# A change to a kernel

A Trainium2 kernel in Tile. Each change is traced through the code before it is run; then its result is given, and at the end why.

## The inputs

From the reference program:

~~~python
D_MODEL = 1024
BATCH = 1
SEQ = 512
DEPTH = 1
DN_HEADS = 8
DN_HEAD_DIM = 128
DN_DIM = DN_HEADS * DN_HEAD_DIM
DN_CHUNK = 64
CONV_WIDTH = 4
SGU_GROUPS = 8
SGU_GROUP_DIM = 128
SGU_DIM = SGU_GROUPS * SGU_GROUP_DIM
SGU_CHUNK = 128
N_GROUPS = 4
EXPERTS_PER_GROUP = 4
N_EXPERTS = N_GROUPS * EXPERTS_PER_GROUP
TOP_K_IN_GROUP = 2
EXPERT_FF = 256
DEEPNORM_ALPHA = (2.0 * DEPTH) ** 0.25
DEEPNORM_BETA = (8.0 * DEPTH) ** -0.25
LN_EPS = 1e-5
NORM_EPS = 1e-6
PROJ_SIZES = (3 * DN_DIM, DN_DIM, DN_HEADS, DN_HEADS, 2 * SGU_DIM, D_MODEL, D_MODEL)
PROJ_DIM = sum(PROJ_SIZES)
kernel_name = "hybrid_deltanet_sgu_hmoe_deepnorm"
_drawn_inputs = setup_inputs
def setup_inputs(seed: int = 0) -> dict:
    key = jax.random.key(seed)
    ks = jax.random.split(key, 24)
    f32 = jnp.float32
    nrm = lambda k, shape, scale: jax.random.normal(k, shape, f32) * scale
    dt = jnp.exp(jax.random.uniform(ks[4], (DEPTH, DN_HEADS), f32,
                                    minval=float(np.log(1e-3)), maxval=float(np.log(1e-1))))
    return {
        "x": nrm(ks[0], (BATCH, SEQ, D_MODEL), 1.0),
        "w_in": nrm(ks[1], (DEPTH, D_MODEL, PROJ_DIM), D_MODEL ** -0.5),
        "conv_w": nrm(ks[2], (DEPTH, CONV_WIDTH, 3 * DN_DIM), CONV_WIDTH ** -0.5),
        "a_log": jnp.log(jax.random.uniform(ks[3], (DEPTH, DN_HEADS), f32, minval=1.0, maxval=16.0)),
        "dt_bias": dt + jnp.log(-jnp.expm1(-dt)),
        "dn_norm_g": 1.0 + nrm(ks[5], (DEPTH, DN_HEAD_DIM), 0.1),
        "w_dn_out": nrm(ks[6], (DEPTH, DN_DIM, D_MODEL), DN_DIM ** -0.5),
        "sgu_ln_g": 1.0 + nrm(ks[7], (DEPTH, SGU_DIM), 0.1),
        "sgu_ln_b": nrm(ks[8], (DEPTH, SGU_DIM), 0.02),
        "spatial_w": nrm(ks[9], (DEPTH, SGU_GROUPS, SGU_CHUNK, SGU_CHUNK), 0.05),
        "spatial_b": 1.0 + nrm(ks[10], (DEPTH, SGU_GROUPS, SGU_CHUNK), 0.1),
        "w_sgu_out": nrm(ks[11], (DEPTH, SGU_DIM, D_MODEL), SGU_DIM ** -0.5),
        "w_out": nrm(ks[12], (DEPTH, D_MODEL, D_MODEL), D_MODEL ** -0.5 * DEEPNORM_BETA),
        "ln1_g": 1.0 + nrm(ks[13], (DEPTH, D_MODEL), 0.1),
        "ln1_b": nrm(ks[14], (DEPTH, D_MODEL), 0.02),
        "router_group_w": nrm(ks[15], (DEPTH, D_MODEL, N_GROUPS), D_MODEL ** -0.5),
        "router_group_b": nrm(ks[16], (DEPTH, N_GROUPS), 0.01),
        "router_expert_w": nrm(ks[17], (DEPTH, D_MODEL, N_EXPERTS), D_MODEL ** -0.5),
        "router_expert_b": nrm(ks[18], (DEPTH, N_EXPERTS), 0.01),
        "expert_w_gate": nrm(ks[19], (DEPTH, N_EXPERTS, D_MODEL, EXPERT_FF), D_MODEL ** -0.5),
        "expert_w_up": nrm(ks[20], (DEPTH, N_EXPERTS, D_MODEL, EXPERT_FF), D_MODEL ** -0.5),
        "expert_w_down": nrm(ks[21], (DEPTH, N_EXPERTS, EXPERT_FF, D_MODEL), EXPERT_FF ** -0.5 * DEEPNORM_BETA),
        "ln2_g": 1.0 + nrm(ks[22], (DEPTH, D_MODEL), 0.1),
        "ln2_b": nrm(ks[23], (DEPTH, D_MODEL), 0.02),
    }
def setup_inputs(seed=0):
    import zlib
    import numpy as np
    out = dict(_drawn_inputs(seed))
    spreads = {}
    factors = {'dn_norm_g': 2.798,
     'sgu_ln_g': 5.025,
     'sgu_ln_b': 45.889,
     'spatial_b': 2.847,
     'router_group_b': 26.886,
     'router_expert_b': 29.559,
     'ln2_b': 2.925}
    for name, (base, spread) in spreads.items():
        noise = np.random.default_rng([zlib.crc32(name.encode()), seed]).standard_normal(out[name].shape)
        drawn = base * np.exp(spread * noise) if base else spread * noise
        out[name] = __import__('jax').numpy.asarray(drawn.astype(out[name].dtype))
    for name, factor in factors.items():
        out[name] = (out[name] * factor).astype(out[name].dtype)
    return out
~~~

## The kernel

This version passes the check below. Parts that the changes do not touch are left out, as marked.

~~~python
import math
from contextlib import ExitStack
import numpy as np
import concourse.bass as bass
import concourse.tile as tile
from concourse import mybir
from concourse._compat import with_exitstack
F32 = mybir.dt.float32
F32R = mybir.dt.float32r
F16 = mybir.dt.float16
BF16 = mybir.dt.bfloat16
I32 = mybir.dt.int32
# ... lines 13 to 15 left out
D = 1024
S = 512
NT = 4
H = 8
KT = 8
NE = 16
FF = 256
ALPHA = 2.0 ** 0.25
LN_EPS = 1e-5
NORM_EPS = 1e-6
NEG = -1e30
CAP = 128
NBLK = S // CAP
COLS = {"q": 0, "k": 1024, "v": 2048, "z": 3072, "ab": 4096, "u": 4112, "vs": 5136, "gdn": 6160, "gsgu": 7184}
@with_exitstack
def body(ctx: ExitStack, tc: tile.TileContext, P: dict, out, dbg=None):
    nc = tc.nc
    dbg = dbg or {}
    V, A, G, T, SP = nc.vector, nc.scalar, nc.gpsimd, nc.tensor, nc.sync
    psA = ctx.enter_context(tc.tile_pool(name="psA", bufs=4, space=bass.MemoryType.PSUM))
    psB = ctx.enter_context(tc.tile_pool(name="psB", bufs=4, space=bass.MemoryType.PSUM))
    dram = ctx.enter_context(tc.tile_pool(name="dram", bufs=1, space=bass.MemoryType.DRAM))
# ... lines 38 to 40 left out
    first = nc.sbuf_base
# ... lines 42 to 52 left out
    def reg(kb, *shape, dt=F32):
        n = int(np.prod(shape))
        o = int(round(kb * 256))
        assert o + n <= n_all, (kb, shape)
        return shaped(place(o, n, dt), shape)
# ... lines 58 to 62 left out
    def pa():
        t = psA.tile([128, 512], F32, name="pa")
        return t
    def pb():
        t = psB.tile([128, 512], F32, name="pb")
        return t
    def v3(ap, b=128):
        return ap.rearrange("p (a b) -> p a b", b=b)
# ... lines 71 to 77 left out
    def cst(*shape, dt=F32, parts=128):
        ap, coff[0] = carve(coff[0], shape, dt, parts)
        return ap
    def temps(kb, limit_kb):
        o = [int(kb * 256)]
        def get(*shape, dt=F32, parts=128):
            ap, o[0] = carve(o[0], shape, dt, parts)
            assert o[0] <= limit_kb * 256, (kb, o)
            return ap
        return get
    et = temps(168, 184)
    jp = et(128, dt=I32)
    G.iota(jp, pattern=[[1, 128]], base=0, channel_multiplier=-1)
    ident = cst(128)
    V.tensor_scalar(ident, jp, 0.0, None, op0=ALU.is_equal)
    def bcast(src_ap, n):
        return bass.AP(tensor=src_ap.tensor, offset=src_ap.offset, ap=[[0, 128], [1, n]])
    def brow(al, src_ap, n):
        t = al(n)
        SP.dma_start(t, bcast(src_ap, n))
        return t
    XR = reg(104, NT, D)
    XHI = regr(0, KT, S)
    XLO = regr(16, KT, S)
    x_in = P["x"][0].rearrange("(i p) d -> p i d", p=128)
    for hh in range(2):
        for i in range(NT):
            SP.dma_start(XR[:, i, hh * 512:hh * 512 + 512], x_in[:, i, hh * 512:hh * 512 + 512])
    w_in = P["w_in"][0]
    K = tc.keep_in_program_order
# ... lines 108 to 110 left out
    def split(raw, lo, hi, eng=V, pin=lambda ins: ins):
        pin(A.activation(hi, raw, AF.Copy))
        pin(eng.tensor_tensor(lo, raw, f_(hi), ALU.subtract))
    def wfetch(src):
        i = wcnt[0]
        wcnt[0] += 1
        raw, lo = both(WRAW[i % 3], KT, 256)
        SP.dma_start(raw, src.rearrange("(k p) n -> p k n", p=128))
        return raw, lo, i
    def wload(src, eng=V, fetched=None):
        raw, lo, i = fetched or wfetch(src)
        hi = regr(WHI[i % 2], KT, 256)
        if fetched is None:
            split(raw, lo, hi, eng)
        else:
            for n in range(2):
                ks = slice(n * KT // 2, (n + 1) * KT // 2)
                split(raw[:, ks], lo[:, ks], hi[:, ks], eng, K)
        return hi, lo
    def wcol(name, cch):
        return w_in[:, COLS[name] + cch * 256:COLS[name] + (cch + 1) * 256]
    wab, wabl = both(183, KT, 16)
    wabh = et(KT, 16, dt=F32R)
    SP.dma_start(wab, w_in[:, COLS["ab"]:COLS["ab"] + 16].rearrange("(k p) n -> p k n", p=128))
    w_k0 = wfetch(wcol("k", 0))
    alog = brow(et, P["a_log"][0], 8)
    dtb = brow(et, P["dt_bias"][0], 8)
    rows = et(128)
    for o, nm in ((0, "conv_w"), (96, "sgu_ln_g"), (104, "sgu_ln_b"), (112, "ln1_g"), (120, "ln1_b")):
        v = P[nm][0]
        v = v.rearrange("j (n c) -> (j n) c", c=128) if nm == "conv_w" else v.rearrange("(n c) -> n c", c=128)
        SP.dma_start(rows[o:o + v.shape[0]], v)
    mixer_only = coff[0]
    ng_b = brow(cst, P["dn_norm_g"][0], 128)
    upper = et(128)
    V.tensor_scalar(upper, jp, 0.0, None, op0=ALU.is_ge)
    ones = cst(128)
    V.memset(ones, 1.0)
    def warm(n):
        p = pb()
        for _ in range(n):
            K(T.matmul(p[:, 0:128], ones, ones, start=True, stop=True))
    warm(8)
    for k in range(KT):
        p = pa()
        for i in range(NT):
            T.transpose(p[:, i * 128:(i + 1) * 128], XR[:, i, k * 128:(k + 1) * 128], ident)
# ... lines 158 to 167 stand in the diff
        for k in range(KT):
            mm3(p, whi[:, k, j * 128:(j + 1) * 128], wlo[:, k, j * 128:(j + 1) * 128],
                XHI[:, k, :] if rh is None else rh(k), XLO[:, k, :] if rl is None else rl(k),
                k == 0, k == KT - 1)
        return p
    def tok_tile(w, i, lh=None, ll=None):
        whi, wlo = w
        p = pa()
        ts = slice(i * 128, (i + 1) * 128)
        for k in range(KT):
            mm3(p[:, :256], (XHI if lh is None else lh)[:, k, ts], (XLO if ll is None else ll)[:, k, ts],
                whi[:, k, :], wlo[:, k, :], k == 0, k == KT - 1)
        return p[:, :256]
    HC = (H, NT)
    split(wab, wabl, wabh, V, K)
    w_k0 = wload(None, V, w_k0)
    p = pa()
    for k in range(KT):
        mm3(p[:16], wabh[:, k, :], wabl[:, k, :], XHI[:, k, :], XLO[:, k, :], k == 0, k == KT - 1)
    p2 = pb()
    T.transpose(p2[:, :128], rows, ident)
    A.activation(colT, p2[:, :128], AF.Copy)
    abT = et(S, parts=16)
    A.activation(abT, p[:16], AF.Copy)
    p = pb()
    pab = p[:, :64].rearrange("p (c a) -> p a c", a=16)
    for i in range(NT):
        T.transpose(p[:, i * 16:(i + 1) * 16], abT[:, i * 128:(i + 1) * 128], ident[:16, :16])
    B8 = lambda ap: ap[:, :, None].to_broadcast([128, H, NT])
    magic = cst(1, dt=I32)
    G.iota(magic, pattern=[[0, 1]], base=0x5f3759df, channel_multiplier=0)
    early = [coff[0]]
    beta = cst(*HC)
    A.activation(beta, pab[:, 8:16], AF.Sigmoid)
    sx, se, su, sl = (et(*HC) for _ in range(4))
    V.tensor_tensor(sx, pab[:, 0:8], B8(dtb), ALU.add)
    A.activation(se, sx, AF.Abs)
    A.activation(se, se, AF.Exp, scale=-1.0)
    V.tensor_scalar(su, se, 1.0, None, op0=ALU.add)
# ... lines 207 to 209 left out
    V.tensor_scalar(su, su, 1.0, None, op0=ALU.subtract)
    V.tensor_tensor(su, se, su, ALU.subtract)
    V.tensor_tensor(sl, sl, su, ALU.add)
    V.scalar_tensor_tensor(sl, sx, 0.0, sl, op0=ALU.max, op1=ALU.add)
# ... lines 214 to 217 left out
    p = pb()
    T.matmul(p[:, 0:32], upper, gfl, start=True, stop=True)
    T.matmul(p[:, 32:64], ones, gfl, start=True, stop=True)
# ... lines 221 to 223 left out
    ngc, nG, Gc, GL, kd = (cst(*HC) for _ in range(5))
# ... lines 225 to 228 left out
    V.tensor_tensor(kd, gl, gc, ALU.subtract)
    A.activation(kd, kd, AF.Exp)
    p = pb()
    T.transpose(p[:32, :128], gc.rearrange("p a b -> p (a b)"), ident)
    gcT = et(128, parts=32)
    V.tensor_copy(gcT, p[:32, :128])
    gcd = dram.tile([32, 128], F32, name="gcd")
    SP.dma_start(gcd, gcT)
    QK = reg(136, NT, H, 128)
    DM = QK
    for c in range(NT):
        src = bass.AP(tensor=gcd.tensor, offset=gcd.offset + c * 128, ap=[[0, 128], [NT * 128, H], [1, 128]])
        SP.dma_start(DM[:, c], src)
        G.affine_select(out=DM[:, c], in_=DM[:, c], compare_op=ALU.is_ge, fill=NEG, base=0, pattern=[[0, 8], [1, 128]],
# ... lines 243 to 260 left out
        A.activation(acc, p, AF.Copy, scale=wc(3))
# ... lines 262 to 269 left out
    for cch in range(4):
# ... lines 271 to 329 left out
    V.tensor_scalar(rs, rs, 0.5, None, op0=ALU.mult)
    for cch in range(4):
# ... lines 332 to 346 left out
    for cch in range(4):
# ... lines 348 to 361 left out
        at, xm = AT[:, c, hs], XM[:, c, hs]
# ... lines 363 to 395 left out
        for hh in range(2):
# ... lines 397 to 434 left out
    for cch in range(4):
# ... lines 436 to 444 left out
        V.tensor_scalar(yi, ti, 1, None, op0=ALU.logical_shift_right)
# ... lines 446 to 462 left out
        for hh in range(2):
# ... lines 464 to 470 left out
    for cch in range(4):
# ... lines 472 to 476 left out
    for cch in range(4):
# ... lines 478 to 485 left out
    G.affine_select(out=WSR, in_=WSR, compare_op=ALU.is_ge, fill=0.0, base=0, pattern=[[0, 8], [-1, 128]],
                    channel_multiplier=1)
    for hh in range(2):
# ... lines 489 to 493 left out
    for hh in range(2):
# ... lines 495 to 500 left out
    st, mv = cst(NT, 4, 6), cst(NT, 2)
    lnt, rst, lna, nmr = (cst(NT) for _ in range(4))
    def ln_part(ap, i, n, parts):
        w = D // parts
        V.bn_stats(st[:, i, n], ap[:, n * w:(n + 1) * w])
# ... lines 506 to 537 left out
    YHI = regr(104, 8, S)
    YLO = regr(152, 8, S)
    SIG = [reg(184, S), reg(186, S)]
    YT = [reg(188, S), reg(190, S)]
    HT = reg(120, NT, D)
    for i in range(NT):
        SP.dma_start(HT[:, i, :], x_in[:, i, :])
    for cch in range(4):
# ... lines 546 to 550 left out
        w2 = wload(P["w_dn_out"][0][:, cols])
        for j in range(2):
            p = chan_tile(w2, j, lambda k: OHI[:, :, k], lambda k: OLO[:, :, k])
            V.tensor_tensor(YT[j], p, SIG[j], ALU.mult)
        w3 = wload(wcol("gsgu", cch))
        for j in range(2):
            p = chan_tile(w3, j)
            A.activation(SIG[j], p, AF.Sigmoid)
        w4 = wload(P["w_sgu_out"][0][:, cols])
        for j in range(2):
            n = cch * 2 + j
            p = chan_tile(w4, j, lambda k: GHI[:, k], lambda k: UG[k][1])
            V.tensor_tensor(SIG[j], p, SIG[j], ALU.mult)
            G.tensor_tensor(YT[j], YT[j], SIG[j], ALU.add)
            A.activation(YHI[:, n], YT[j], AF.Copy)
            V.tensor_tensor(YLO[:, n], YT[j], f_(YHI[:, n]), ALU.subtract)
    GR_RAW = [0, 8, 16, 24, 72, 80, 88, 96, 136, 144, 168, 176, 104, 112, 64]
    GR_HI = [56, 32, 40, 48]
    order = []
    for e in range(NE + 1):
        if e < NE:
# ... lines 572 to 575 left out
    def eload(n):
        if n >= len(order):
            return
        e, part = order[n]
        kb = GR_RAW[n % len(GR_RAW)]
        if part < 2:
            raw, lo = both(kb, 4, 512)
            ks = slice(part * 512, part * 512 + 512)
            SP.dma_start(raw[:, :, 0:FF], P["expert_w_gate"][0][e][ks].rearrange("(k p) f -> p k f", p=128))
            SP.dma_start(raw[:, :, FF:512], P["expert_w_up"][0][e][ks].rearrange("(k p) f -> p k f", p=128))
        else:
            raw, lo = both(kb, 2, D)
            SP.dma_start(raw, P["expert_w_down"][0][e].rearrange("(k p) d -> p k d", p=128))
        raws[order[n]] = raw, lo
    def esplit(n, eng=None):
        if n >= len(order):
            return
        e, part = order[n]
        raw, lo = raws[order[n]]
        kb = GR_HI[n % len(GR_HI)]
        hi = regr(kb, 4, 512) if part < 2 else regr(kb, 2, D)
        ready[order[n]] = hi, lo
        halves = (slice(0, 2), slice(2, 4)) if part < 2 else (slice(0, 1), slice(1, 2))
        for s in halves:
            K(A.activation(hi[:, s], raw[:, s], AF.Copy))
        def rest(eng):
            for s in halves:
                K(eng.tensor_tensor(lo[:, s], raw[:, s], f_(hi[:, s]), ALU.subtract))
        if eng == "later":
            return rest
        rest(eng or (V if part < 2 or e > 13 else G))
    LNR = reg(184, 2, D)
    def ln_rows(gname, bname, dst):
        SP.dma_start(dst[:, 0], bcast(P[gname][0], D))
        SP.dma_start(dst[:, 1], bcast(P[bname][0], D))
    ln_rows("ln1_g", "ln1_b", LNR)
    wr = reg(192, KT, 20)
    SP.dma_start(wr[:, :, 0:4], P["router_group_w"][0].rearrange("(k p) n -> p k n", p=128))
    SP.dma_start(wr[:, :, 4:20], P["router_expert_w"][0].rearrange("(k p) n -> p k n", p=128))
    late = temps(early[0] / 256, early[1] / 256)
    rb = late(20)
    SP.dma_start(rb[:, 0:4], bcast(P["router_group_b"][0], 4))
    SP.dma_start(rb[:, 4:20], bcast(P["router_expert_b"][0], 16))
    wrs = late(2, 20)
    wrg = cst(KT, 20)
    V.tensor_tensor(wrg, wr, colT[:, 120:128, None].to_broadcast([128, KT, 20]), ALU.mult)
    V.tensor_reduce(wrs[:, 1], wrg.rearrange("p k n -> p n k"), axis=AX.X, op=ALU.add)
    V.tensor_tensor(wrg, wr, colT[:, 112:120, None].to_broadcast([128, KT, 20]), ALU.mult)
    V.tensor_reduce(wrs[:, 0], wrg.rearrange("p k n -> p n k"), axis=AX.X, op=ALU.add)
    p = pb()
    T.matmul(p[:, 0:40], ones, wrs, start=True, stop=True)
    gsb = late(2, 20)
# ... lines 628 to 651 stand in the diff
    ones_b = late(128, dt=BF16)
    V.memset(ones_b, 1.0)
    iof, irb, pid = late(16), late(128, dt=BF16), late(1)
    G.iota(iof, pattern=[[1, 16]], base=0, channel_multiplier=0, allow_small_or_imprecise_dtypes=True)
    G.iota(irb, pattern=[[1, 128]], base=0, channel_multiplier=0, allow_small_or_imprecise_dtypes=True)
    G.iota(pid, pattern=[[0, 1]], base=0, channel_multiplier=1, allow_small_or_imprecise_dtypes=True)
    below, places = late(4, 4), late(2, 4)
    G.iota(below, pattern=[[1, 4], [-1, 4]], base=0, channel_multiplier=0, allow_small_or_imprecise_dtypes=True)
    V.tensor_scalar(below, below, 0.0, None, op0=ALU.is_gt)
    G.iota(places, pattern=[[1, 2], [1, 4]], base=-3, channel_multiplier=0, allow_small_or_imprecise_dtypes=True)
    eps1 = late(1)
    G.memset(eps1, LN_EPS)
# ... lines 664 to 673 stand in the diff
        A.activation(b, b, AF.Identity, scale=rst[:, i:i + 1], bias=nmr[:, i:i + 1])
# ... lines 675 to 694 stand in the diff
        V.tensor_reduce(ra, cmp, axis=AX.X, op=ALU.add)
        V.tensor_reduce(rb_, cmp.rearrange("p g j k -> p g k j"), axis=AX.X, op=ALU.add)
        V.tensor_tensor(ra, ra, rb_, ALU.subtract)
# ... lines 698 to 754 stand in the diff
            esplit(nxt[0])
            nxt[0] += 1
    NL = 12
    sli, idx, gsl = cst(NT, 2, dt=I32), cst(16, dt=I32), cst(16)
    rke = cst(NE - NL, NT)
    rkv = rke.rearrange("p e i -> p i e")
    def rank_tokens(dst, ro):
        p = pb()
        for i in range(NT):
            for n in range(2):
                for m in range(2):
                    T.matmul(p[:, 0:16], ro[:, i, n], TE[:, i, n, m], start=i + n + m == 0,
                             stop=i == NT - 1 and n + m == 2)
        V.tensor_copy(dst, p[:, 0:16])
    rank_tokens(idx, RO)
    p = pb()
    for i in range(NT):
        T.matmul(p[:, 0:16], ones_b, EA[:, i], start=i == 0, stop=i == NT - 1)
    cmx = rt(1)
    V.tensor_reduce(cmx, p[:, 0:16], axis=AX.X, op=ALU.max)
    cmi = cst(1, dt=I32)
    V.tensor_copy(cmi, cmx)
    XG = [reg(o, D) for o in (184, 188, 192, 160, 164)]
    def gather(e):
        if e < NE:
            return G.indirect_dma_start(out=XG[e % 5], out_offset=None, in_=hD,
                                        in_offset=bass.IndirectOffsetOnAxis(ap=idx[:, e:e + 1], axis=0))
# ... lines 782 to 787 stand in the diff
    V.tensor_tensor(ge, lg[:, :, 0:4], gm[:, :, None].to_broadcast([128, NT, 4]), ALU.subtract)
    A.activation(ge, ge, AF.Exp)
    V.tensor_reduce(pg, ge, axis=AX.X, op=ALU.add)
    V.tensor_scalar(pg, pg, ALPHA, None, op0=ALU.mult)
    ml, e2, t1, eid, s32 = rt(NT, 2), rt(NT), rt(NT), cst(NT, 2), rt(NT, 2, 16)
    V.tensor_tensor(s32, EO, lg[:, :, None, 4:20].to_broadcast([128, NT, 2, 16]), ALU.mult)
    V.tensor_reduce(ml, s32, axis=AX.X, op=ALU.add)
    V.tensor_tensor(e2, ml[:, :, 1], ml[:, :, 0], ALU.subtract)
    A.activation(e2, e2, AF.Exp)
    V.scalar_tensor_tensor(t1, e2, 1.0, pg, op0=ALU.add, op1=ALU.mult)
    V.reciprocal(gt[:, :, 0], t1)
# ... lines 799 to 885 stand in the diff
    V.scalar_tensor_tensor(slf, eid, float(CAP), rk2, op0=ALU.mult, op1=ALU.add)
    V.scalar_tensor_tensor(slf, ovr, float(ZROW), slf, op0=ALU.mult, op1=ALU.add)
    V.tensor_scalar(sli, slf, float(ZROW), None, op0=ALU.min)
    rs4 = cst(NT, NE - NL, 2)
    V.tensor_tensor(rs4.rearrange("p i e n -> p i n e"), EO[:, :, :, NL:NE],
                    rk2[:, :, :, None].to_broadcast([128, NT, 2, NE - NL]), ALU.mult)
    V.tensor_reduce(rkv, rs4, axis=AX.X, op=ALU.add)
    V.scalar_tensor_tensor(rkv, EA[:, :, NL:NE], -1.0, rkv, op0=ALU.add, op1=ALU.add)
    XGH, XGL = regr(152, KT, 128), regr(156, KT, 128)
    SGB, FHH = cst(FF), cst(2, 128, dt=F32R)
    FHL = carve(mixer_only, (2, 128), F32R)[0]
    yD = dram.tile([ZROW + 1, D], F32, name="yD")
    Y_LAST = [(regr(o, D), regr(o + 4, D)) for o in (136, 144, 168, 176)]
    OHT = [regr(o, S) for o in (188, 190, 192, 194)]
    def turn(e, hh):
        if e >= NE:
            return
        p = pb()
        for u in range(4):
            k = hh * 4 + u
            K(T.transpose(p[:, u * 128:(u + 1) * 128], XG[e % 5][:, k * 128:(k + 1) * 128], ident))
        hs = slice(hh * 4, hh * 4 + 4)
        K(A.activation(XGH[:, hs], v3(p), AF.Copy))
        K(V.tensor_tensor(XGL[:, hs], v3(p), f_(XGH[:, hs]), ALU.subtract))
    pgu = {}
    used = [0]
    def kmm3(*args):
        K(T.matmul(args[0], args[1], args[3], start=args[5], stop=False))
        K(T.matmul(args[0], args[1], args[4], start=False, stop=False))
        K(T.matmul(args[0], args[2], args[3], start=False, stop=args[6]))
    def gate_up(e, part):
        if e >= NE:
            return
        if part == 0:
            pgu[e] = pa()
        wh, wl = ready[(e, part)]
        for k in range(4):
            kk = part * 4 + k
            kmm3(pgu[e], XGH[:, kk], XGL[:, kk], wh[:, k], wl[:, k], kk == 0, kk == KT - 1)
        used[0] += 1
        eload(used[0] - 1 + len(GR_RAW))
    def down(e, n):
        wh, wl = ready[(e, 2)]
        p = pa()
        ns = slice(n * 512, (n + 1) * 512)
        for f in range(2):
            kmm3(p, FHH[:, f], FHL[:, f], wh[:, f, ns], wl[:, f, ns], f == 0, f == 1)
        if n == 1:
            used[0] += 1
            eload(used[0] - 1 + len(GR_RAW))
        w_ = gsl[:, e:e + 1]
        yo = XG[(e + 2) % 5]
        if e >= NL:
            yh, yl = Y_LAST[e - NL]
            K(A.activation(yh[:, ns], p, AF.Copy, scale=w_))
            K(V.scalar_tensor_tensor(yl[:, ns], p, w_, f_(yh[:, ns]), op0=ALU.mult, op1=ALU.subtract))
        elif n == 0:
            K(V.tensor_scalar(yo[:, ns], p, w_, None, op0=ALU.mult))
        else:
            K(A.activation(yo[:, ns], p, AF.Copy, scale=w_))
            SP.dma_start(yD[e * CAP:(e + 1) * CAP], yo)
    def swiglu(e):
        if e < NE:
            K(A.activation(SGB, pgu[e][:, 0:FF], AF.Silu))
            K(V.tensor_tensor(SGB, SGB, pgu[e][:, FF:512], ALU.mult))
    acc = {}
    def rows_of_last(i, n, ms, pool=pb):
        if ms[0] == 0:
            acc[i, n] = pool()
        for m in ms:
            for y in Y_LAST[m]:
                K(T.matmul(acc[i, n], OHT[m][:, i * 128:(i + 1) * 128], y[:, n * 512:(n + 1) * 512],
                           start=m == 0 and y is Y_LAST[m][0], stop=m == NE - NL - 1 and y is Y_LAST[m][1]))
    EPS2 = LN_EPS / ALPHA ** 2
    eps2 = cst(1)
    G.memset(eps2, EPS2)
# ... lines 962 to 974 stand in the diff
    turn(1, 1)
    swiglu(0)
    splits()
    rkD = dram.tile([(NE - NL) * NT, 128], F32, name="rkD")
    p = pb()
    T.transpose(p[:(NE - NL) * NT, :128], rke.rearrange("p e i -> p (e i)"), ident)
    rkT = cst(128, parts=(NE - NL) * NT)
    A.activation(rkT, p[:(NE - NL) * NT, :128], AF.Copy)
    SP.dma_start(rkD, rkT)
    for e in range(NE):
        gate_up(e + 1, 0)
        if e < NE - 2:
            splits()
        p = pb()
        for f in range(2):
            K(T.transpose(p[:, f * 128:(f + 1) * 128], SGB[:, f * 128:(f + 1) * 128], ident))
        K(A.activation(FHH, v3(p[:, 0:256]), AF.Copy))
        K(V.tensor_tensor(FHL, v3(p[:, 0:256]), f_(FHH), ALU.subtract))
        turn(e + 2, 0)
        if e == NE - 1:
            rows_of_last(1, 0, (0, 1))
        gate_up(e + 1, 1)
        splits()
        turn(e + 2, 1)
        gather(e + 5)
        if e == NL - 2:
            OHR = reg(24, NE - NL, NT, 128)
            SP.dma_start(OHR, bass.AP(tensor=rkD.tensor, offset=rkD.offset,
                                      ap=[[0, 128], [NT * 128, NE - NL], [128, NT], [1, 128]]))
        swiglu(e + 1)
        splits()
        down(e, 0)
        down(e, 1)
        if e == NE - 2:
            rows_of_last(0, 0, (0, 1))
            rows_of_last(0, 1, (0, 1))
        if e == NL:
            YG = [[reg(o + 4 * n, D) for n in range(2)] for o in (72, 80, 88, 96)]
            for i in range(NT):
                for n in range(2):
                    K(G.indirect_dma_start(out=YG[i][n], out_offset=None, in_=yD,
                                           in_offset=bass.IndirectOffsetOnAxis(ap=sli[:, i, n:n + 1], axis=0)))
            for i in range(NT):
                for n in range(2):
                    K(G.tensor_tensor(HT[:, i], HT[:, i], YG[i][n], ALU.add))
        if e == NL:
            for m in range(NE - NL):
                K(V.tensor_scalar(OHT[m], OHR[:, m].rearrange("p i t -> p (i t)"), pid, None, op0=ALU.is_equal))
        if e == NE - 3:
            LNR2 = reg(160, 2, D)
            ln_rows("ln2_g", "ln2_b", LNR2)
    out_v = out.rearrange("b (i p) d -> p (b i) d", p=128)
    lsm, lnm, lss, lsd = cst(NT, 2), cst(NT), cst(NT), cst(NT)
    K(A.activation(lsd[:, 0:1], eps2, AF.Sqrt))
    JUNK = reg(32, NT, D)
    def total(i):
        for n in range(2):
            h_ = HT[:, i, n * 512:(n + 1) * 512]
            K(V.scalar_tensor_tensor(h_, acc[i, n], 1.0, h_, op0=ALU.mult, op1=ALU.add, accum_out=lsm[:, i, n:n + 1]))
        K(V.tensor_scalar(lnm[:, i:i + 1], lsm[:, i, 0:1], lsm[:, i, 1:2], -1.0 / D, op0=ALU.add, op1=ALU.mult))
        K(A.activation(JUNK[:, i], HT[:, i], AF.Square, bias=lnm[:, i:i + 1], accum_out=lss[:, i:i + 1]))
        K(A.activation(lsd[:, i:i + 1], lss[:, i:i + 1], AF.Sqrt, scale=1.0 / D, bias=eps2))
    def inv_std(i):
        c = slice(i, i + 1)
        K(V.tensor_scalar(lnt[:, c], lss[:, c], -0.5 / D, -0.5 * EPS2, op0=ALU.mult, op1=ALU.add))
        K(V.reciprocal(rst[:, c], lsd[:, c]))
        K(V.tensor_scalar(lna[:, c], rst[:, c], rst[:, c], lnt[:, c], op0=ALU.mult, op1=ALU.mult))
        K(V.tensor_scalar(rst[:, c], lna[:, c], 1.5, rst[:, c], op0=ALU.add, op1=ALU.mult))
        K(V.tensor_tensor(nmr[:, c], lnm[:, c], rst[:, c], ALU.mult))
    def half1(i, w):
        a = HT[:, i, 0:w]
        K(V.scalar_tensor_tensor(a, a, lnm[:, i:i + 1], LNR2[:, 0, 0:w], op0=ALU.add, op1=ALU.mult))
    def half2(i, w):
        a, b = HT[:, i, 0:w], HT[:, i, w:D]
        K(A.activation(b, b, AF.Identity, scale=rst[:, i:i + 1], bias=nmr[:, i:i + 1]))
        K(V.scalar_tensor_tensor(a, a, rst[:, i:i + 1], LNR2[:, 1, 0:w], op0=ALU.mult, op1=ALU.add))
        K(G.tensor_tensor(b, b, LNR2[:, 0, w:D], ALU.mult))
# ... lines 1052 to 1091 left out
~~~

## The check

Each version is built for the chip and then run in the instruction-level simulator with its race detector on. The run must end, and the outputs must be finite and agree with the reference within bounds. A version can fail by a data race, a semaphore race, a deadlock, NaN or inf, wrong values, a read of memory that it has not written, or a refusal by the build. The simulator fills memory that was never written with NaN and refuses most reads of bytes that still belong to an earlier tile. Tile gives a tile its slot at its first write; tiles of one tag take their slots in the order in which the code first writes them, while other ready work may be reordered; a deadlock over slots is found when the kernel is built. The race detector takes semaphore waits and drains, with what follows from them, as order. Queue order serves between TensorE's matmuls and transposes, except in the row-tile case below; on another engine it does not order a compute instruction's write after an earlier compute instruction's read, whatever the distance. It also counts as data races, when nothing orders them, two engines on one PSUM bank and 32-partition quadrant, reads included; two matmuls from different row tiles of one tiling mode into one bank and quadrant; and two Pool instructions in which different Q7 cores both read or both write the same 16 partitions, the cores being counted from each operand's start partition. A wait on an engine's compute instruction covers its earlier compute instructions. Most reads of SBUF or PSUM bytes last written under another tensor's name are refused, padding included.

## Change 1, to the kernel above

~~~diff
--- before.py
+++ after.py
@@ -158,10 +158,10 @@
         K(A.activation(XHI[:, k, :], p, AF.Copy))
         K(V.tensor_tensor(XLO[:, k, :], p, f_(XHI[:, k, :]), ALU.subtract))
     colT = cst(128)
-    def mm3(o, lh, ll, rh, rl, first, last):
-        T.matmul(o, lh, rh, start=first, stop=False)
-        T.matmul(o, lh, rl, start=False, stop=False)
-        T.matmul(o, ll, rh, start=False, stop=last)
+    def mm3(o, lh, ll, rh, rl, first, last, pin=lambda ins: ins):
+        pin(T.matmul(o, lh, rh, start=first, stop=False))
+        pin(T.matmul(o, lh, rl, start=False, stop=False))
+        pin(T.matmul(o, ll, rh, start=False, stop=last))
     def chan_tile(w, j, rh=None, rl=None):
         whi, wlo = w
         p = pa()
@@ -628,24 +628,33 @@
     V.tensor_copy(gsb[:, 0], p[:, 0:20])
     V.tensor_tensor(gsb[:, 1], p[:, 20:40], rb, ALU.add)
     wo = P["w_out"][0]
-    def out_tile(w, cch, i):
-        p = tok_tile(w, i, YHI, YLO)
-        hc = HT[:, i, cch * 256:(cch + 1) * 256]
-        V.scalar_tensor_tensor(hc, hc, ALPHA, p, op0=ALU.mult, op1=ALU.add)
-        ln_part(HT[:, i], i, cch, 4)
-    for cch in (0, 1):
-        w = wload(wo[:, cch * 256:(cch + 1) * 256])
-        for i in range(NT):
-            out_tile(w, cch, i)
-    w2 = wload(wo[:, 512:768])
-    w3 = wload(wo[:, 768:1024])
+    wq, po = {}, {}
+    def out_half(cch, i, hh):
+        whi, wlo = wq[cch]
+        if hh == 0:
+            po[cch, i] = pa()
+        p = po[cch, i][:, 0:256]
+        ts = slice(i * 128, (i + 1) * 128)
+        for k in range(hh * 4, hh * 4 + 4):
+            mm3(p, YHI[:, k, ts], YLO[:, k, ts], whi[:, k], wlo[:, k], k == 0, k == KT - 1, K)
+        if hh == 1:
+            hc = HT[:, i, cch * 256:(cch + 1) * 256]
+            V.scalar_tensor_tensor(hc, hc, ALPHA, p, op0=ALU.mult, op1=ALU.add)
+            ln_part(HT[:, i], i, cch, 4)
+    for cch in range(4):
+        wq[cch] = wload(wo[:, cch * 256:(cch + 1) * 256])
+        if cch < 2:
+            for i in range(NT):
+                for hh in range(2):
+                    out_half(cch, i, hh)
     for n in range(12):
         eload(n)
     hD = dram.tile([S, D], F32, name="hD")
     lg = late(NT, 20)
     lgT = late(128, parts=20)
     lgb = late(20)
-    jp2 = late(128, dt=I32)
+    rt = temps(48, 54)
+    jp2 = rt(128, dt=I32)
     G.iota(jp2, pattern=[[1, 128]], base=0, channel_multiplier=-1)
     upper_s = late(128, dt=BF16)
     V.tensor_scalar(upper_s, jp2, 0.0, None, op0=ALU.is_gt)
@@ -664,10 +673,9 @@
     lns = late(NT)
     A.activation(lns[:, 0:1], eps1, AF.Sqrt)
     PT = [reg(192 + n, 2, 128) for n in range(4)]
-    rt = temps(48, 54)
     RO = reg(54, NT, 2, 128, dt=BF16)
     EO, EA, rk2 = cst(NT, 2, 16), cst(NT, 16, dt=BF16), cst(NT, 2)
-    TE = rt(NT, 2, 2, 16, dt=BF16)
+    TE = late(NT, 2, 2, 16, dt=BF16)
     cmp, ra, rb_, oh2, s16 = rt(5, 4, 4), rt(5, 4), rt(5, 4), rt(2, 5, 4), rt(16)
     def normalize(i, w):
         a, b = HT[:, i, 0:w], HT[:, i, w:D]
@@ -675,20 +683,49 @@
         G.tensor_tensor(b, b, LNR[:, 0, w:D], ALU.mult)
         G.tensor_tensor(b, b, LNR[:, 1, w:D], ALU.add)
         V.scalar_tensor_tensor(a, a, rst[:, i:i + 1], LNR[:, 1, 0:w], op0=ALU.mult, op1=ALU.add)
-    def logits_part(i, cch, plg):
+    ptc, plg, ptl = [0], {}, {}
+    def transposes(i, cch):
         p = pb()
         for u in range(2):
             k = cch * 2 + u
-            T.transpose(p[:, u * 128:(u + 1) * 128], HT[:, i, k * 128:(k + 1) * 128], ident)
-        A.activation(PT[cch], v3(p[:, 0:256]), AF.Copy)
+            K(T.transpose(p[:, u * 128:(u + 1) * 128], HT[:, i, k * 128:(k + 1) * 128], ident))
+        ptl[i, cch] = PT[ptc[0] % 4]
+        ptc[0] += 1
+        A.activation(ptl[i, cch], v3(p[:, 0:256]), AF.Copy)
+    def logits_part(i, cch):
+        if cch == 0:
+            plg[i] = pa()
         for u in range(2):
             k = cch * 2 + u
-            T.matmul(plg[:20, :128], wrg[:, k, :], PT[cch][:, u], start=k == 0, stop=k == KT - 1)
+            K(T.matmul(plg[i][:20, :128], wrg[:, k, :], ptl[i, cch][:, u], start=k == 0, stop=k == KT - 1))
+        if cch == 3:
+            A.activation(lgT, plg[i][:20, :128], AF.Copy)
     def rank_one_hot(ro, rk, i):
         for n in range(2):
             V.tensor_scalar(ro[:, i, n], irb, rk[:, i, n:n + 1], None, op0=ALU.is_equal)
-    def route(i):
-        lj = lg[:, i].rearrange("p (g j) -> p g j", j=4)
+    def finish(i):
+        w = 384 if i < NT - 1 else 704
+        plt = pb()
+        K(T.transpose(plt[:, :20], lgT, ident[:20, :20]))
+        c = slice(i, i + 1)
+        V.bn_aggr(mv[:, i], st[:, i, 0:4])
+        A.activation(lns[:, c], mv[:, i, 1:2], AF.Sqrt, bias=eps1)
+        V.tensor_scalar(lnt[:, c], mv[:, i, 1:2], -0.5, -0.5 * LN_EPS, op0=ALU.mult, op1=ALU.add)
+        a, b = HT[:, i, 0:w], HT[:, i, w:D]
+        V.scalar_tensor_tensor(a, a, mv[:, i, 0:1], LNR[:, 0, 0:w], op0=ALU.subtract, op1=ALU.mult)
+        V.reciprocal(rst[:, c], lns[:, c])
+        V.tensor_scalar(lna[:, c], rst[:, c], rst[:, c], lnt[:, c], op0=ALU.mult, op1=ALU.mult)
+        V.tensor_scalar(rst[:, c], lna[:, c], 1.5, rst[:, c], op0=ALU.add, op1=ALU.mult)
+        V.scalar_tensor_tensor(nmr[:, c], mv[:, i, 0:1], -1.0, rst[:, c], op0=ALU.mult, op1=ALU.mult)
+        A.activation(b, b, AF.Identity, scale=rst[:, i:i + 1], bias=nmr[:, i:i + 1])
+        G.tensor_tensor(b, b, LNR[:, 0, w:D], ALU.mult)
+        G.tensor_tensor(b, b, LNR[:, 1, w:D], ALU.add)
+        V.scalar_tensor_tensor(a, a, rst[:, i:i + 1], LNR[:, 1, 0:w], op0=ALU.mult, op1=ALU.add)
+        stored[i] = SP.dma_start(hD[i * 128:(i + 1) * 128], HT[:, i])
+        V.scalar_tensor_tensor(lgb, gsb[:, 0], nmr[:, i:i + 1], gsb[:, 1], op0=ALU.mult, op1=ALU.add)
+        V.scalar_tensor_tensor(lg[:, i], plt[:, :20], rst[:, i:i + 1], lgb, op0=ALU.mult, op1=ALU.add)
+        gj = lambda ap: ap.rearrange("p (g j) -> p g j", j=4)
+        lj = gj(lg[:, i])
         full = [128, 5, 4, 4]
         V.tensor_tensor(cmp, lj[:, :, None, :].to_broadcast(full), lj[:, :, :, None].to_broadcast(full), ALU.is_ge)
         V.tensor_tensor(cmp, cmp, below[:, None].to_broadcast(full), ALU.mult)
@@ -698,57 +735,31 @@
         V.tensor_tensor(oh2, ra[:, None].to_broadcast([128, 2, 5, 4]),
                         places[:, :, None].to_broadcast([128, 2, 5, 4]), ALU.is_le)
         goh = oh2[:, 0, 0, :, None].to_broadcast([128, 4, 4])
-        gj = lambda ap: ap.rearrange("p (g j) -> p g j", j=4)
         V.tensor_tensor(gj(EA[:, i]), oh2[:, 1, 1:5], goh, ALU.mult)
         V.tensor_tensor(gj(EO[:, i, 0]), oh2[:, 0, 1:5], goh, ALU.mult)
         V.tensor_tensor(EO[:, i, 1], EA[:, i], EO[:, i, 0], ALU.subtract)
+    def ranks(i):
         p = pb()
         for m in range(i + 1):
-            T.matmul(p[:, 0:16], upper_s if m == i else ones_b, EA[:, m], start=m == 0, stop=m == i)
+            K(T.matmul(p[:, 0:16], upper_s if m == i else ones_b, EA[:, m], start=m == 0, stop=m == i))
         for n in range(2):
             V.scalar_tensor_tensor(s16, EO[:, i, n], 1.0, p[:, 0:16], op0=ALU.mult, op1=ALU.mult,
                                    accum_out=rk2[:, i, n:n + 1])
+        rank_one_hot(RO, rk2, i)
         V.tensor_scalar(TE[:, i, :, 0], EO[:, i], float(128 * i), None, op0=ALU.mult)
         V.tensor_scalar(TE[:, i, :, 1], EO[:, i], pid, None, op0=ALU.mult)
-        rank_one_hot(RO, rk2, i)
-    def finish(i, plg):
-        w = 640
-        A.activation(lgT, plg[:20, :128], AF.Copy)
-        p = pb()
-        T.transpose(p[:, :20], lgT, ident[:20, :20])
-        c = slice(i, i + 1)
-        V.bn_aggr(mv[:, i], st[:, i, 0:4])
-        A.activation(lns[:, c], mv[:, i, 1:2], AF.Sqrt, bias=eps1)
-        V.tensor_scalar(lnt[:, c], mv[:, i, 1:2], -0.5, -0.5 * LN_EPS, op0=ALU.mult, op1=ALU.add)
-        a = HT[:, i, 0:w]
-        V.scalar_tensor_tensor(a, a, mv[:, i, 0:1], LNR[:, 0, 0:w], op0=ALU.subtract, op1=ALU.mult)
-        V.reciprocal(rst[:, c], lns[:, c])
-        V.tensor_scalar(lna[:, c], rst[:, c], rst[:, c], lnt[:, c], op0=ALU.mult, op1=ALU.mult)
-        V.tensor_scalar(rst[:, c], lna[:, c], 1.5, rst[:, c], op0=ALU.add, op1=ALU.mult)
-        V.scalar_tensor_tensor(nmr[:, c], mv[:, i, 0:1], -1.0, rst[:, c], op0=ALU.mult, op1=ALU.mult)
-        normalize(i, w)
-        SP.dma_start(hD[i * 128:(i + 1) * 128], HT[:, i])
-        V.scalar_tensor_tensor(lgb, gsb[:, 0], nmr[:, i:i + 1], gsb[:, 1], op0=ALU.mult, op1=ALU.add)
-        V.scalar_tensor_tensor(lg[:, i], p[:, :20], rst[:, i:i + 1], lgb, op0=ALU.mult, op1=ALU.add)
-        route(i)
-    later = []
-    for i in (0, 1):
-        out_tile(w2, 2, i)
-    for i in range(NT):
-        if i == 2:
-            out_tile(w2, 2, 2)
-            out_tile(w2, 2, 3)
-        if i == 3:
-            esplit(0, V)
-        plg = pb()
-        for cch in range(3):
-            logits_part(i, cch, plg)
-        out_tile(w3, 3, i)
-        logits_part(i, 3, plg)
-        finish(i, plg)
-    for n in range(12, len(GR_RAW)):
-        eload(n)
-    later = esplit(1, "later")
+    stored = {}
+    for step in """c20a c20b c21a t00 c21b l00 t01 c22a l01 t02 c22b l02 t10 c30a l10 t11 c30b l11 t12 c31a t03 l12
+                   c31b l03 t20 c32a f0 t13 l20 t21 c32b l13 l21 t22 c23a f1 t23 l22 r0 c23b l23 t30 c33a f2 l30 t31
+                   r1 c33b l31 t32 l32 t33 r2 l33 f3 r3""".split():
+        kind, v = step[0], [int(x) for x in step[1:3] if x.isdigit()]
+        if kind == "c":
+            out_half(v[0], v[1], int(step[3] == "b"))
+        else:
+            {"t": transposes, "l": logits_part, "f": finish, "r": ranks}[kind](*v)
+    eload(12)
+    with tc.issue_after(stored[NT - 1].ins):
+        eload(13)
     nxt = [2]
     def splits(n=1):
         for _ in range(n):
@@ -782,6 +793,8 @@
     gather(0)
     second = gather(1)
     warm(8)
+    esplit(0, V)
+    later = esplit(1, "later")
     gt = cst(NT, 2)
     ge, pg, gm = rt(NT, 4), rt(NT), rt(NT)
     V.tensor_reduce(gm, lg[:, :, 0:4], axis=AX.X, op=ALU.max)
@@ -799,87 +812,12 @@
     V.tensor_tensor(gt[:, :, 1], gt[:, :, 0], e2, ALU.mult)
     V.tensor_tensor(s32, EO, iof[:, None, None, :].to_broadcast([128, NT, 2, 16]), ALU.mult)
     V.tensor_reduce(eid, s32, axis=AX.X, op=ALU.add)
-    yO = dram.tile([(NBLK - 1) * NE * CAP, D], F32, name="yO")
-    iD = dram.tile([NE * (NBLK - 1), CAP, 1], I32, name="iD")
-    with tc.issue_after(second.ins):
-        most = nc.values_load(cmi[0:1, 0:1], min_val=0, max_val=S,
-                              skip_runtime_bounds_check_because="a count of tokens")
-    gto = cst(NT, 2)
-    with tc.If(most > CAP):
-        OW, OX, OXT, OY = reg(40, 2048), reg(160, D), reg(164, KT, 128), reg(160, D)
-        OS, OFT = reg(164, FF), reg(165, FF)
-        ORO = reg(164, NT, 2, 128, dt=BF16)
-        oidx, ork, oi = cst(NBLK - 1, 16, dt=I32), cst(NT, 2), cst(1, dt=I32)
-        V.tensor_scalar(gto, rk2, float(CAP), None, op0=ALU.is_ge)
-        V.tensor_tensor(gto, gt, gto, ALU.mult)
-        for b in range(1, NBLK):
-            V.tensor_scalar(ork, rk2, float(CAP * b), None, op0=ALU.subtract)
-            for i in range(NT):
-                rank_one_hot(ORO, ork, i)
-            rank_tokens(oidx[:, b - 1], ORO)
-            SP.dma_start(iD.rearrange("(e b) p o -> p b (e o)", b=NBLK - 1)[:, b - 1], oidx[:, b - 1])
-        with tc.For_i(0, NE, 1) as eo:
-            wex = lambda nm, r: P[nm][0][bass.ds(eo, 1)].rearrange("o (k p) f -> p (o k) f", p=128)[:, r]
-            for b in range(1, NBLK):
-                SP.dma_start(oi, iD[bass.ds(eo * (NBLK - 1) + (b - 1), 1)].rearrange("b p o -> p (b o)"))
-                G.indirect_dma_start(out=OX, out_offset=None, in_=hD,
-                                     in_offset=bass.IndirectOffsetOnAxis(ap=oi[:, 0:1], axis=0))
-                for hh in range(2):
-                    p = pb()
-                    for u in range(4):
-                        k = hh * 4 + u
-                        T.transpose(p[:, u * 128:(u + 1) * 128], OX[:, k * 128:(k + 1) * 128], ident)
-                    V.tensor_copy(OXT[:, hh * 4:hh * 4 + 4], v3(p))
-                p = pa()
-                OGU = OW.rearrange("p (k f) -> p k f", f=512)
-                for hh in range(2):
-                    ks = slice(hh * 4, hh * 4 + 4)
-                    SP.dma_start(OGU[:, :, 0:FF], wex("expert_w_gate", ks))
-                    SP.dma_start(OGU[:, :, FF:512], wex("expert_w_up", ks))
-                    for k in range(4):
-                        T.matmul(p, OXT[:, hh * 4 + k], OGU[:, k], start=hh + k == 0, stop=hh * 4 + k == KT - 1)
-                A.activation(OS, p[:, 0:FF], AF.Silu)
-                V.tensor_tensor(OS, OS, p[:, FF:512], ALU.mult)
-                p = pb()
-                for f in range(2):
-                    T.transpose(p[:, f * 128:(f + 1) * 128], OS[:, f * 128:(f + 1) * 128], ident)
-                V.tensor_copy(OFT, p[:, 0:256])
-                OD = OW.rearrange("p (k d) -> p k d", d=D)
-                SP.dma_start(OD, wex("expert_w_down", slice(0, 2)))
-                for n in range(2):
-                    p = pa()
-                    ns = slice(n * 512, (n + 1) * 512)
-                    for f in range(2):
-                        T.matmul(p, OFT[:, f * 128:(f + 1) * 128], OD[:, f, ns], start=f == 0, stop=f == 1)
-                    V.tensor_copy(OY[:, ns], p)
-                SP.dma_start(yO[bass.ds(eo * ((NBLK - 1) * CAP) + (b - 1) * CAP, CAP)], OY)
-        osl, oslf = cst(NT, 2, dt=I32), cst(NT, 2)
-        V.tensor_scalar(oslf, rk2, float(-CAP), 0.0, op0=ALU.add, op1=ALU.max)
-        V.scalar_tensor_tensor(oslf, eid, float((NBLK - 1) * CAP), oslf, op0=ALU.mult, op1=ALU.add)
-        V.tensor_copy(osl, oslf)
-        for i in range(NT):
-            for n in range(2):
-                G.indirect_dma_start(out=OX, out_offset=None, in_=yO,
-                                     in_offset=bass.IndirectOffsetOnAxis(ap=osl[:, i, n:n + 1], axis=0))
-                V.scalar_tensor_tensor(HT[:, i], OX, gto[:, i, n:n + 1], HT[:, i], op0=ALU.mult, op1=ALU.add)
-    A.activation(gto[:, 0, 0:1], ones[:, 0:1], AF.Copy)
-    warm(3)
-    later2 = esplit(2, "later")
-    nxt[0] = 3
     GE, GB = cst(NT, 2, 16), cst(NT, 2, 3, 16, dt=BF16)
     V.tensor_tensor(GE, EO, gt[:, :, :, None].to_broadcast([128, NT, 2, 16]), ALU.mult)
     for n in range(3):
         V.tensor_copy(GB[:, :, :, n], GE)
         if n < 2:
             V.tensor_tensor(GE, GE, GB[:, :, :, n], ALU.subtract)
-    p = pb()
-    for i in range(NT):
-        for n in range(2):
-            T.matmul(p[:, 0:48], RO[:, i, n], GB[:, i, n].rearrange("p a b -> p (a b)"),
-                     start=i + n == 0, stop=i == NT - 1 and n == 1)
-    V.tensor_copy(gsl, p[:, 0:16])
-    V.tensor_tensor(gsl, gsl, p[:, 16:32], ALU.add)
-    V.tensor_tensor(gsl, gsl, p[:, 32:48], ALU.add)
     ZROW = NL * CAP
     slf, ovr = cst(NT, 2), cst(NT, 2)
     V.tensor_scalar(ovr, rk2, float(CAP), None, op0=ALU.is_ge)
@@ -962,13 +900,87 @@
     G.memset(SGB[0:1], 0.0)
     for n in range(4):
         SP.dma_start(yD[ZROW:ZROW + 1, n * 256:(n + 1) * 256], SGB[0:1])
-    for e in range(2, 5):
-        gather(e)
+    gather(2)
     turn(0, 0)
     turn(0, 1)
     later(V)
-    later2(V)
     gate_up(0, 0)
+    p = pb()
+    for i in range(NT):
+        for n in range(2):
+            T.matmul(p[:, 0:48], RO[:, i, n], GB[:, i, n].rearrange("p a b -> p (a b)"),
+                     start=i + n == 0, stop=i == NT - 1 and n == 1)
+    V.tensor_copy(gsl, p[:, 0:16])
+    V.tensor_tensor(gsl, gsl, p[:, 16:32], ALU.add)
+    V.tensor_tensor(gsl, gsl, p[:, 32:48], ALU.add)
+    yO = dram.tile([(NBLK - 1) * NE * CAP, D], F32, name="yO")
+    iD = dram.tile([NE * (NBLK - 1), CAP, 1], I32, name="iD")
+    with tc.issue_after(second.ins):
+        most = nc.values_load(cmi[0:1, 0:1], min_val=0, max_val=S,
+                              skip_runtime_bounds_check_because="a count of tokens")
+    gto = cst(NT, 2)
+    with tc.If(most > CAP):
+        OW, OX, OXT, OY = reg(40, 2048), reg(160, D), reg(164, KT, 128), reg(160, D)
+        OS, OFT = reg(164, FF), reg(165, FF)
+        ORO = reg(164, NT, 2, 128, dt=BF16)
+        oidx, ork, oi = cst(NBLK - 1, 16, dt=I32), cst(NT, 2), cst(1, dt=I32)
+        V.tensor_scalar(gto, rk2, float(CAP), None, op0=ALU.is_ge)
+        V.tensor_tensor(gto, gt, gto, ALU.mult)
+        for b in range(1, NBLK):
+            V.tensor_scalar(ork, rk2, float(CAP * b), None, op0=ALU.subtract)
+            for i in range(NT):
+                rank_one_hot(ORO, ork, i)
+            rank_tokens(oidx[:, b - 1], ORO)
+            SP.dma_start(iD.rearrange("(e b) p o -> p b (e o)", b=NBLK - 1)[:, b - 1], oidx[:, b - 1])
+        with tc.For_i(0, NE, 1) as eo:
+            wex = lambda nm, r: P[nm][0][bass.ds(eo, 1)].rearrange("o (k p) f -> p (o k) f", p=128)[:, r]
+            for b in range(1, NBLK):
+                SP.dma_start(oi, iD[bass.ds(eo * (NBLK - 1) + (b - 1), 1)].rearrange("b p o -> p (b o)"))
+                G.indirect_dma_start(out=OX, out_offset=None, in_=hD,
+                                     in_offset=bass.IndirectOffsetOnAxis(ap=oi[:, 0:1], axis=0))
+                for hh in range(2):
+                    p = pb()
+                    for u in range(4):
+                        k = hh * 4 + u
+                        T.transpose(p[:, u * 128:(u + 1) * 128], OX[:, k * 128:(k + 1) * 128], ident)
+                    V.tensor_copy(OXT[:, hh * 4:hh * 4 + 4], v3(p))
+                p = pa()
+                OGU = OW.rearrange("p (k f) -> p k f", f=512)
+                for hh in range(2):
+                    ks = slice(hh * 4, hh * 4 + 4)
+                    SP.dma_start(OGU[:, :, 0:FF], wex("expert_w_gate", ks))
+                    SP.dma_start(OGU[:, :, FF:512], wex("expert_w_up", ks))
+                    for k in range(4):
+                        T.matmul(p, OXT[:, hh * 4 + k], OGU[:, k], start=hh + k == 0, stop=hh * 4 + k == KT - 1)
+                A.activation(OS, p[:, 0:FF], AF.Silu)
+                V.tensor_tensor(OS, OS, p[:, FF:512], ALU.mult)
+                p = pb()
+                for f in range(2):
+                    T.transpose(p[:, f * 128:(f + 1) * 128], OS[:, f * 128:(f + 1) * 128], ident)
+                V.tensor_copy(OFT, p[:, 0:256])
+                OD = OW.rearrange("p (k d) -> p k d", d=D)
+                SP.dma_start(OD, wex("expert_w_down", slice(0, 2)))
+                for n in range(2):
+                    p = pa()
+                    ns = slice(n * 512, (n + 1) * 512)
+                    for f in range(2):
+                        T.matmul(p, OFT[:, f * 128:(f + 1) * 128], OD[:, f, ns], start=f == 0, stop=f == 1)
+                    V.tensor_copy(OY[:, ns], p)
+                SP.dma_start(yO[bass.ds(eo * ((NBLK - 1) * CAP) + (b - 1) * CAP, CAP)], OY)
+        osl, oslf = cst(NT, 2, dt=I32), cst(NT, 2)
+        V.tensor_scalar(oslf, rk2, float(-CAP), 0.0, op0=ALU.add, op1=ALU.max)
+        V.scalar_tensor_tensor(oslf, eid, float((NBLK - 1) * CAP), oslf, op0=ALU.mult, op1=ALU.add)
+        V.tensor_copy(osl, oslf)
+        for i in range(NT):
+            for n in range(2):
+                G.indirect_dma_start(out=OX, out_offset=None, in_=yO,
+                                     in_offset=bass.IndirectOffsetOnAxis(ap=osl[:, i, n:n + 1], axis=0))
+                V.scalar_tensor_tensor(HT[:, i], OX, gto[:, i, n:n + 1], HT[:, i], op0=ALU.mult, op1=ALU.add)
+    A.activation(gto[:, 0, 0:1], ones[:, 0:1], AF.Silu)
+    for e in range(3, 5):
+        gather(e)
+    splits()
+    eload(14)
     turn(1, 0)
     splits()
     gate_up(0, 1)
~~~

### Trace

1. Hunks in order.
- `mm3` gains a `pin` argument.
- `out_tile` becomes `out_half`: one `pa` tile per (cch, i), eight k-steps in two halves, matmuls pinned by `K`.
- `rt = temps(48, 54)` moves up; `jp2` goes from `late` to `rt`.
- `TE` goes from `rt` to `late`.
- `logits_part` splits into `transposes` (tag `pb`, ring `PT[ptc % 4]`) and `logits_part` (`plg` now of tag `pa`, copy to `lgT`). `finish` absorbs `normalize` and routing, `w` is 384 or 704.
- `ranks` is new; a step string drives the order; `eload(12)`, `eload(13)` follow.
- `esplit(0)` and `esplit(1)` move after the first two gathers.
- The `If` block, `warm(3)`, `later2` and the `gsl` matmuls leave their place.
- `gsl` and the `If` reappear after `gate_up(0, 0)`; `gather(3)`, `gather(4)`, `splits()`, `eload(14)` follow.

2. Weights and parsing. The four `wload` calls keep their old order: `wq[2]` overwrites `WHI[i % 2]` after the cch 0 tiles, `wq[3]` after the cch 1 tiles. "c20a" gives v = [2, 0] and hh = 0; "f0" gives [0]. `start` is `k == 0` in half a, `stop` is `k == 7` in half b. The string holds both halves of c20 to c23 and c30 to c33. `stored` is bound before the first `finish` call.

3. Does each transpose read finished, unnormalised `HT`? Columns of cch 0 and 1 are done before the string. t02 follows c20b, t12 c21b, t03 c30b, t13 c31b, t22 c22b, t23 c32b, t32 c23b, t33 c33b. f0 follows t03, f1 t13, f2 t23, f3 t33, so normalisation comes after all four transposes of its tile. `bn_aggr(mv[:, i], st[:, i, 0:4])` finds four `bn_stats` each time: for i = 2 these are the two early ones, c22b and c32b.

4. `PT` ring. Slots in order: t00 0, t01 1, t02 2, t10 3, t11 0, t12 1, t03 2, t20 3, t13 0, t21 1, t22 2, t23 3, t30 0, t31 1, t32 2, t33 3. Is a slot rewritten before its reader? l00 precedes t11, l01 t12, l02 t03, l10 t20, l11 t13, l12 t21, l03 t22, l20 t23, l13 t30, l21 t31, l22 t32, l23 t33. Every reader stands ahead of the rewrite.

5. Single buffer `lgT`. Writes and reads alternate: l03, f0, l13, f1, l23, f2, l33, f3. Each `plt` transpose gets its own tile's logits, and each accumulation runs k = 0 to 7 in order.

6. `pa` slots, four. Live tiles: at c22a, plg0 and c22 (c21 ends at c21b). At c30a, plg0, plg1, c30. At c31a, plg0, plg1, c31, since c30b released c30. l03 frees plg0. At l20, plg1, c32, plg2. At c23a, plg2 and c23. At l30, c33 and plg3. The peak is 3. Would strict rotation deadlock, c31 being the fourth tile after plg0 while l03 is pinned behind c31a? Tile takes slots from a free pool, and the slots of c22 and c30 are released by VectorE instructions traced earlier, so c31 is served. Interleaved groups live in separate tiles, hence separate banks. The Trainium skill, "PSUM — Partial Sum Buffer", says a first matmul clears written-bits only in its own bank, so plg0 and plg1 survive their neighbours' starts.

7. `pb` slots. A transpose tile ends at its ScalarE copy, `plt` at the `lg` line of the same `finish`, the `ranks` tile at its two accumulating reads. In traced order each closes inside its own step, well under four.

8. `ranks(i)` reads `EA[:, 0..i]` and `EO[:, i]`. r0 stands after f1, r1 after f2, r2 after f2, r3 after f3, so all are written. `RO`, `rk2` and both `m` planes of `TE` are written for i = 0 to 3 before `rank_tokens(idx, RO)`. The split 384 + 640 or 704 + 320 covers 1024 columns with the same operations as `normalize`.

9. Swap of `jp2` and `TE`. `jp2` is 128 × 4 = 512 bytes; `TE` is 4·2·2·16 × 2 = 512 bytes; both regions keep their totals up to alignment. Does the iota at 48 KiB hit live data? `YHI` is 104–120, `YLO` 152–168, `HT` 120–136, and no `GR_RAW` entry covers 48. `WRAW` and `WHI` are left out. The old `route(0)` wrote `TE` at those same bytes before `out_tile(w3, 3, 1)` and `out_tile(w2, 2, 2)` and gave right values, so the last two weight sets are not there. `upper_s` reads `jp2` right after its write.

10. Expert loads and splits. `eload(12)` at 104 and `eload(13)` at 112 overwrite `YHI` after c33b, its last reader. `esplit(0)` writes 56–64 and `esplit(1)` 32–40, clear of `rt` and of `RO` at 54–56. `later(V)` still precedes `gate_up(0, 1)`. Formerly `esplit(2)` ran and `nxt` was set to 3; now `nxt` stays 2 and the added `splits()` runs `esplit(2)` and leaves 3, the same count at `turn(1, 0)`. `gate_up(0, 0)` issues `eload(15)` into 0–8 after its matmuls read that raw. `eload(14)` into 64 comes before any `esplit(14)` looks up `raws`.

11. Moved `gsl` block. It reads `RO` and `GB`. `esplit(3)` overwrites 48–56 only at the `splits()` after `turn(1, 0)`, later in program order. `gsl` is first read in `down(0, 0)`.

12. Moved `If`, taken or not. It writes `OW` at 40–48, which is `GR_HI[2]`; `esplit(2)` now follows it. It writes 160–168, which are `XG[3]` and `XG[4]`; those gathers follow it too. `XGH` and `XGL` span 152–160, `XG[0..2]` span 184–196, both untouched. It reads `TE`, `rk2`, `gt`, `eid`, `irb`, all written earlier. Its update of `HT` comes after the `hD` stores and before the later `YG` adds. `gather(2)` overwrites the `PT` bytes after l33.

13. New condition: `pgu[0] = pa()` opens its accumulation before the `If` and closes it in `gate_up(0, 1)` afterwards. The body then has three `pa` slots, and in traced order each of its `pa` tiles is read out before the next is opened. A live tile keeps its slot, so body starts land in other banks and the partial sum stays. How the builder treats a PSUM tile held across a conditional block, the Trainium skill does not say.

14. Removed pieces. `warm(3)` wrote a scratch bank; Tile derives waits from accesses. `Silu` of `ones` into `gto[:, 0, 0:1]` is finite, legal on ScalarE, and no printed line reads it later. `stored[NT - 1].ins` uses the handle form of `second.ins`, here on a plain DMA; the edge only delays `eload(13)`.

15. Weighing. The printed lines show no fault: the step string respects every producer, ring and slot count, and the aliased regions are rewritten after their last readers. The riskiest new access is the open accumulation in `pgu[0]` across the `If`, closed by `pgu[e] = pa()` holding its own bank until `swiglu(0)` reads it. The residual risk is a build refusal or slot deadlock there. The version is expected to pass.

Verdict before the run: it passes the check (chance of passing: 75 in 100).

### Result

The version deadlocked.

~~~text
DeadlockException: Deadlock detected!
Tile pa_5599 (needed by I-5474, BassTileConditionalBlock from kernel.py::922) is waiting for a slot of tag 'pa' (without tag= or offset=, a tile's tag is its name) of pool 'psA' (bufs=4); only 1 of that tag's slots is held (by pa_5435), but this control-flow block can't start until as many are free as its body uses.
If the tiles on a line above must be live at the same time, raise bufs= for their tag or give some of them another tag.
  line 1100, in kernel: with tile.TileContext(nc) as tc:
~~~

## Trying a fix

The message says that I-5474, a conditional block, needs tile pa_5599 from psA (bufs=4), of which one slot is held by pa_5435, and that the block starts only when as many are free as its body uses. The only `pa` tile open at the `If` is `pgu[0]`: the change moved the `If` behind `gate_up(0, 0)`, and `swiglu(0)` reads that tile afterwards. The body opens three `pa` tiles for each of three values of `b`, nine in all, so it takes all four slots; three are free, and the fourth is released only by work behind the block. Step 13 counted the body's tiles one after another and missed this entry condition. A repair must end the body's claim on psA. Moving `gate_up(0, 0)` back would also do, but would undo the new order.

~~~diff
--- before.py
+++ after.py
@@ -945,5 +945,5 @@
                         T.transpose(p[:, u * 128:(u + 1) * 128], OX[:, k * 128:(k + 1) * 128], ident)
                     V.tensor_copy(OXT[:, hh * 4:hh * 4 + 4], v3(p))
-                p = pa()
+                p = pb()
                 OGU = OW.rearrange("p (k f) -> p k f", f=512)
                 for hh in range(2):
@@ -962,5 +962,5 @@
                 SP.dma_start(OD, wex("expert_w_down", slice(0, 2)))
                 for n in range(2):
-                    p = pa()
+                    p = pb()
                     ns = slice(n * 512, (n + 1) * 512)
                     for f in range(2):
~~~

With both lines on `pb`, the body uses no slot of psA, and `pgu[0]` keeps its own bank. The `pb` tiles of `turn(0, 0)`, `turn(0, 1)` and `gsl` end before the `If`, so all four slots of psB can be free. Inside, each tile is read out before the next step needs its result, and the shapes match. The remaining risk is a second fault, a race or wrong value in the reordered routing, that the build stopped short of showing. Chance of passing: 80 in 100.

The patched version passed the check.

The run confirms that freeing psA of the body's tiles ends the deadlock; it does not show whether the branch was taken, and the patched version was not run on a chip. The patch cures the fault and keeps `gate_up(0, 0)` ahead of the `If`. It gives up the second set of slots inside the body: all its PSUM tiles now share the four of `pb`. The try's sentence "A repair must end the body's claim on psA" was too strict: it is enough that the body uses no more `pa` slots than are free when the block has to start, and the try itself names another repair.

## Why change 1 failed

The deciding rule comes from the builder's message, not from a skill page: a control-flow block starts only when as many slots of a tag are free as its body uses, however short each tile's life in the body is. Before the change the same `If` stood ahead of every `gate_up`, so no `pgu` tile existed when the block had to start.

On a chip. The build stops while the instructions are being ordered, so no program exists and nothing reaches a chip.

The trace in hindsight. Step 13 reached the place and closed it wrongly: "The body then has three `pa` slots, and in traced order each of its `pa` tiles is read out before the next is opened." The order of the reads is told rightly there, but it does not settle whether the block can start. The step assumed that a block's slots are granted tile by tile, as in straight-line code, although it left the builder's treatment open. Step 15 named a slot deadlock there as a residual risk, yet still expected a pass. Its sentence that the printed lines show no fault was false, since both the tile held in `pgu[0]` and the body's nine `pa()` tiles are printed.

The printed code showed more `pa()` tiles in the body than `bufs=4` allows at once, and a last reader in `swiglu(0)` that stands behind the block. The passing original opened no `pgu` tile before the block, so it gave no support. The exact entry rule appears only in the message, but the open question warranted a lower chance.

Step 6 has a slip: `plg[1]` opens at l10, just after c30a. The peak of 3 stands.

To carry over. When a change moves a `tc.If` block or the code around it, list the pool tiles first written before the block and last read after it, and count the body's tiles of the same tag against `bufs`. If tiles that the body does not use, and that are released only by work that must stay behind the block, leave fewer slots of the tag free than the body uses, the build deadlocks; where the body uses every slot, one such tile is enough.
